# A change to a kernel

A Trainium2 kernel in Tile for eight cores. Each change is traced through the code before it is run; then its result is given, and at the end why.

## The inputs

From the reference program:

~~~python
D_MODEL = 2048
BATCH = 1
SEQ = 256
DEPTH = 1
SSM_EXPAND = 2
D_INNER = SSM_EXPAND * D_MODEL
SSM_HEAD_DIM = 64
SSM_HEADS = D_INNER // SSM_HEAD_DIM
SSM_GROUPS = 8
SSM_HEADS_PER_GROUP = SSM_HEADS // SSM_GROUPS
SSM_STATE = 128
SSM_CONV = 4
SSM_CHUNK = 256
D_XBC = D_INNER + 2 * SSM_GROUPS * SSM_STATE
ATTN_HEAD_DIM = 128
ATTN_HEADS = D_MODEL // ATTN_HEAD_DIM
D_ATTN = ATTN_HEADS * ATTN_HEAD_DIM
MOBA_BLOCK = 256
MOBA_TOPK = 3
MOBA_QCHUNK = 32
REL_BUCKETS = 32
REL_MAX_DIST = 128
D_FF = 5632
FFN_CONV = 3
EPS = 1e-6
IN_SPLITS = (D_INNER, D_XBC, SSM_HEADS, D_ATTN, D_ATTN, D_ATTN, 2 * D_MODEL)
D_IN_PROJ = sum(IN_SPLITS)
kernel_name = "hybrid_ssd_moba_convffn"
_drawn_inputs = setup_float32
def setup_float32(seed: int = 0) -> dict:
    key = jax.random.key(0)
    ks = jax.random.split(key, 24)
    f32 = jnp.float32
    def nrm(k, shape, scale):
        return jax.random.normal(k, shape, f32) * scale
    dt0 = jnp.exp(jax.random.uniform(ks[5], (DEPTH, SSM_HEADS), f32, math.log(1e-3), math.log(1e-1)))
    return {
        "x": nrm(ks[0], (BATCH, SEQ, D_MODEL), 1.0),
        "attn_norm_w": 1.0 + nrm(ks[1], (DEPTH, D_MODEL), 0.02),
        "w_in": nrm(ks[2], (DEPTH, D_MODEL, D_IN_PROJ), D_MODEL ** -0.5),
        "b_gate": nrm(ks[3], (DEPTH, 2 * D_MODEL), 0.02),
        "ssm_conv_w": nrm(ks[4], (DEPTH, SSM_CONV, D_XBC), SSM_CONV ** -0.5),
        "ssm_conv_b": nrm(ks[6], (DEPTH, D_XBC), 0.02),
        "ssm_dt_bias": dt0 + jnp.log(-jnp.expm1(-dt0)),
        "ssm_a_log": jnp.log(jax.random.uniform(ks[7], (DEPTH, SSM_HEADS), f32, 1.0, 16.0)),
        "ssm_d": 1.0 + nrm(ks[8], (DEPTH, SSM_HEADS), 0.1),
        "ssm_norm_w": 1.0 + nrm(ks[9], (DEPTH, D_INNER), 0.02),
        "q_norm_w": 1.0 + nrm(ks[10], (DEPTH, ATTN_HEAD_DIM), 0.02),
        "k_norm_w": 1.0 + nrm(ks[11], (DEPTH, ATTN_HEAD_DIM), 0.02),
        "rel_bias": nrm(ks[12], (REL_BUCKETS, ATTN_HEADS), 0.5),
        "w_ssm_out": nrm(ks[13], (DEPTH, D_INNER, D_MODEL), D_INNER ** -0.5),
        "w_attn_out": nrm(ks[14], (DEPTH, D_ATTN, D_MODEL), D_ATTN ** -0.5),
        "w_out": nrm(ks[15], (DEPTH, D_MODEL, D_MODEL), D_MODEL ** -0.5),
        "ffn_norm_w": 1.0 + nrm(ks[16], (DEPTH, D_MODEL), 0.02),
        "w_up": nrm(ks[17], (DEPTH, D_MODEL, 2 * D_FF), D_MODEL ** -0.5),
        "ffn_conv_w": nrm(ks[18], (DEPTH, FFN_CONV, 2 * D_FF), FFN_CONV ** -0.5),
        "ffn_conv_b": nrm(ks[19], (DEPTH, 2 * D_FF), 0.02),
        "w_down": nrm(ks[20], (DEPTH, D_FF, D_MODEL), D_FF ** -0.5),
    }
def setup_float32(seed=0):
    import zlib
    import numpy as np
    out = dict(_drawn_inputs(seed))
    spreads = {}
    factors = {'attn_norm_w': 3.18,
     'b_gate': 8.0,
     'ssm_conv_b': 3.889,
     'ssm_norm_w': 5.463,
     'q_norm_w': 8.0,
     'k_norm_w': 8.0,
     'ffn_norm_w': 4.356,
     'ffn_conv_b': 4.303,
     'ssm_d': 42.442}
    for name, (base, spread) in spreads.items():
        noise = np.random.default_rng([zlib.crc32(name.encode()), seed]).standard_normal(out[name].shape)
        drawn = base * np.exp(spread * noise) if base else spread * noise
        out[name] = __import__('jax').numpy.asarray(drawn.astype(out[name].dtype))
    for name, factor in factors.items():
        out[name] = (out[name] * factor).astype(out[name].dtype)
    return out
def setup_inputs():
    return {k: jnp.asarray(v).astype(jnp.bfloat16) for k, v in setup_float32(0).items()}
~~~

## The kernel

This version passes the check below. Parts that the changes do not touch are left out, as marked.

~~~python
import math
import ml_dtypes
import numpy as np
import concourse.bass as bass
from concourse import mybir
AX = ("core_a", "core_b", "hbm")
F32 = mybir.dt.float32
BF = mybir.dt.bfloat16
ACT = mybir.ActivationFunctionType
ALU = mybir.AluOpType
D = 2048
S = 256
KT = 16
NEG = -1e30
EPS = 1e-6
OFF_Z, OFF_X = 0, 4096
OFF_B, OFF_C = 8192, 9216
OFF_DT = 10240
OFF_Q = 10304
OFF_K, OFF_V = OFF_Q + 2048, OFF_Q + 4096
OFF_G = OFF_Q + 6144
GROUPS = [list(range(8))]
# ... lines 23 to 35 left out
def _bucket(dist):
    n = np.maximum(dist, 0)
    nf = np.maximum(n, 1).astype(np.float32)
    large = 16 + (np.log(nf / np.float32(16)) / np.float32(math.log(8)) * np.float32(16)).astype(np.int32)
    large = np.minimum(large, 31)
    return np.where(n < 16, n, large)
# ... lines 42 to 58 left out
def kernel(tc, ins, outs):
    nc = tc.nc
    V, A, P, T, SY = nc.vector, nc.scalar, nc.gpsimd, nc.tensor, nc.sync
# ... lines 62 to 66 left out
    def cols(w, off, n, stride):
        return w[0][:, bass.ds(ps_ * stride + off, n)].rearrange("(k p) n -> p k n", p=128)
    from contextlib import ExitStack
    with ExitStack() as root:
        root.enter_context(tc.manual_schedule(engines={mybir.EngineType.PE, mybir.EngineType.Activation, mybir.EngineType.DVE, mybir.EngineType.Pool, mybir.EngineType.SP}))
        const = root.enter_context(tc.tile_pool(name="const", bufs=1))
        wts = root.enter_context(tc.tile_pool(name="wts", bufs=1))
        exch = root.enter_context(tc.tile_pool(name="exch", bufs=1))
        keep = root.enter_context(tc.tile_pool(name="keep", bufs=1))
        dram = root.enter_context(tc.tile_pool(name="dram", bufs=1, space=bass.MemoryType.DRAM))
        pmm = root.enter_context(tc.tile_pool(name="pmm", bufs=4, space=bass.MemoryType.PSUM))
        paux = root.enter_context(tc.tile_pool(name="paux", bufs=4, space=bass.MemoryType.PSUM))
        def mm_ps(name):
            return pmm.tile([128, 512], F32, tag="mm", name=name)
        def aux_ps(name, dt=F32):
            return paux.tile([128, 512 if dt == F32 else 1024], dt, tag="aux", name=name)
        ph1 = ExitStack()
        p1 = ph1.enter_context(tc.tile_pool(name="p1", bufs=1))
        p0 = ph1.enter_context(tc.tile_pool(name="p0", bufs=1))
        wz = p1.tile([128, 256], BF, name="wz")
        V.memset(wz[:], 0.0)
        pw = paux.tile([128, 512], F32, tag="aux", name="ps_warm")
        for _ in range(14):
            T.matmul(pw[:, 0:256], lhsT=wz[:, 0:128], rhs=wz[:], start=True, stop=True)
        dum = p1.tile([128, 1], BF, name="dum")
        chain = []
        def after(inst, dep, why):
            tc.add_manual_dep(inst.ins, dep.ins.name, mybir.DependencyInfo(mybir.DependencyClass.Sync, mybir.DependencyReason.DATA), reason=why)
        def wdma(dst, src, depth=3):
            d = SY.dma_start(out=dst, in_=src)
            if len(chain) >= depth:
                after(d, chain[-depth], "bounded weight prefetch depth")
            chain.append(d)
            return d
        cbf = const.tile([128, 512], BF, name="cbf")
        ident, triu, ones, tmask = cbf[:, 0:128], cbf[:, 128:256], cbf[:, 256:384], cbf[:, 128:512]
        x = p0.tile([128, 2, D], BF, name="x", offset=0)
        xin = ins["x"][0].rearrange("(t p) n -> p t n", p=128)
        v1 = const.tile([16, 128], BF, name="v1")
        for t in range(2):
            A.dma_start(out=x[:, t, 0:512], in_=xin[:, t, 0:512])
        A.dma_start(out=v1[:], in_=ins["attn_norm_w"][0].rearrange("(k p) -> k p", p=128))
# ... lines 109 to 113 left out
        va = const.tile([6, 5, 128], BF, name="va")
        dtb = const.tile([128, 2, 8], BF, name="dtb")
        cw = ins["ssm_conv_w"][0]
        cb_ = ins["ssm_conv_b"][0]
        vc = const.tile([8, 128], BF, name="vc")
        qkb = const.tile([128, 2, 128], BF, name="qkb")
        tab = const.tile([64, 2], BF, name="tab")
        cbig = const.tile([128, 1408], BF, name="cbig")
        P.memset(cbig[32:64, 0:1024], 0.0)
        P.memset(cbig[64:128, 0:1024], 0.0)
        dcol = const.tile([128, 4], BF, name="dcol")
        sel, oh = cbig[:, 0:1024], cbig[0:64, 1024:1408]
        vg = const.tile([6, 128], BF, name="vg")
        xsl = p1.tile([128, 2, 256], BF, name="xsl")
        vb = const.tile([11, 4, 128], BF, name="vb")
# ... lines 129 to 164 left out
        def sdma(n):
            with nc.allow_non_contiguous_dma(reason="few tiny vectors"):
                for _ in range(min(n, len(smalls_))):
                    d, sr = smalls_.pop(0)
                    SY.dma_start(out=d, in_=sr)
        w_in = ins["w_in"]
        def wt(off, shape, name, dt=BF):
            return wts.tile(shape, dt, name=name, offset=off)
        w_dt = const.tile([128, KT, 8], BF, name="w_dt")
# ... lines 174 to 177 left out
        w_q = wt(40960, [128, KT, 256], "w_q")
        w_k = wt(49152, [128, KT, 256], "w_k")
# ... lines 180 to 209 left out
        xpad = p1.tile([128, 2, 4, 256], BF, name="xpad")
        onec = const.tile([128, 1], F32, name="onec")
        V.memset(onec[:], 1.0)
        mhalf = const.tile([128, 1], F32, name="mhalf")
        V.memset(mhalf[:], -0.5)
        spl = p1.tile([128, 2, 128], BF, name="spl")
        P.memset(spl[:], 0.0)
        P.memset(xpad[:], 0.0)
        def rsqrt(dst, src, n):
            P.tensor_tensor(dst, src, mhalf[:].to_broadcast([128, n]), ALU.pow)
        def hilo(dst, src):
            V.tensor_copy(dst[:, 0, :], src)
            V.tensor_tensor(dst[:, 1, :], src, dst[:, 0, :], ALU.subtract)
        def bcast(ps, hl, i):
            for part in range(2):
                T.matmul(ps, lhsT=hl[:, part, i:i + 1].to_broadcast([128, 128]), rhs=ident, start=(part == 0), stop=(part == 1))
        anw = const.tile([128, 16], F32, name="anw")
        ssq = p1.tile([128, 2, 2], F32, name="ssq")
        rx = p1.tile([128, 2], F32, name="rx")
        junk = p0.tile([128, 2, 1024], BF, name="junk", offset=8192)
        hT = p1.tile([128, KT, S], BF, name="hT")
# ... lines 231 to 247 left out
        def xs_part(k0, k1):
            for j in range(4):
                for k in range(k0, k1):
                    T.matmul(pxs[j][:, 0:S], lhsT=w_xs[:, k, j * 128:(j + 1) * 128], rhs=hT[:, k, :], start=(k == 0), stop=(k == KT - 1))
        def xs_quarter(q):
            xs_part(4 * q, 4 * q + 4)
# ... lines 254 to 270 left out
        rbx = p1.tile([128, S], F32, name="rbx")
        rxh = p1.tile([128, 2, 2], BF, name="rxh")
        hilo(rxh, rx[:])
        e1s = exch.tile([128, 8, 4, S], BF, name="e1s", offset=0)
        e1a = exch.tile([128, 8, 2, S], BF, name="e1a", offset=16384)
        ctx1 = tc.collective(replica_groups=GROUPS, shared_outs=[e1s[:], e1a[:]], sems=2)
        cc = ctx1.__enter__()
        xsT = p1.tile([128, 4, S], BF, name="xsT")
        bcT = p1.tile([128, 2, S], BF, name="bcT")
        vav = const.tile([128, 40], F32, name="vav")
        cvw = lambda k, j: vav[:, 8 * k + j:8 * k + j + 1]
        cvb = lambda j: vav[:, 32 + j:33 + j]
        def proj(w, ps):
            for k in range(KT):
                T.matmul(ps, lhsT=w(k), rhs=hT[:, k, :], start=(k == 0), stop=(k == KT - 1))
        def conv_a(ps):
            u0 = p1.tile([128, S], F32, tag="u0", name="u0", bufs=4)
            V.tensor_tensor(u0[:], ps, rbx[:], ALU.mult)
            return u0
        def conv_b(j, u0):
            acc = p1.tile([128, S], F32, tag="acc", name="acc", bufs=4)
            A.activation(acc[:], u0[:], ACT.Identity, bias=cvb(j), scale=cvw(3, j))
            return acc
        def conv_c(j, u0, acc):
            for sh in (1, 2, 3):
                V.scalar_tensor_tensor(acc[:, sh:S], u0[:, 0:S - sh], cvw(3 - sh, j), acc[:, sh:S], ALU.mult, ALU.add)
# ... lines 297 to 310 left out
        def conv_pair(js, us, accs, shs=(1, 2, 3)):
            for sh in shs:
                for j, u0, acc in zip(js, us, accs):
                    V.scalar_tensor_tensor(acc[:, sh:S], u0[:, 0:S - sh], cvw(3 - sh, j), acc[:, sh:S], ALU.mult, ALU.add)
        u = [None] * 6
        ac = [None] * 6
        dtr = p1.tile([128, 2, 8], F32, name="dtr")
        dt = p1.tile([128, 2, 8], F32, name="dt")
        dte = p1.tile([128, 2, 8], F32, name="dte")
        dtA = p1.tile([128, 2, 8], F32, name="dtA")
        aneg = p1.tile([128, 8], F32, name="aneg")
# ... lines 322 to 335 left out
        rx2 = p1.tile([128, 2], F32, name="rx2")
        acs = p1.tile([128, 2, 8], F32, name="acs")
        nacs = p1.tile([128, 2, 8], F32, name="nacs")
        res = p1.tile([128, 2, 8], F32, name="res")
        dtp = p1.tile([128, 2, 24], BF, name="dtp")
        def split3(dst, src):
            P.tensor_copy(dst[:, :, 0:8], src[:])
            P.tensor_tensor(res[:], src[:], dst[:, :, 0:8], ALU.subtract)
            P.tensor_copy(dst[:, :, 8:16], res[:])
            P.tensor_tensor(res[:], res[:], dst[:, :, 8:16], ALU.subtract)
            P.tensor_copy(dst[:, :, 16:24], res[:])
        split3(dtp, dtA)
        def small_acs():
            pac = aux_ps("ps_acs")
            T.matmul(pac[:, 0:24], lhsT=triu, rhs=dtp[:, 0, :], start=True, stop=True)
            T.matmul(pac[:, 24:48], lhsT=ones, rhs=dtp[:, 0, :], start=True, stop=False)
            T.matmul(pac[:, 24:48], lhsT=triu, rhs=dtp[:, 1, :], start=False, stop=True)
            V.tensor_reduce(acs[:], pac[:, 0:48].rearrange("p (t a h) -> p t h a", t=2, a=3), mybir.AxisListType.X, ALU.add)
            P.tensor_scalar(nacs[:], acs[:], -1.0, None, ALU.mult)
            split3(spl, acs)
        splT = p1.tile([128, S], BF, name="splT")
        def small_spl():
            psp = aux_ps("ps_spl", BF)
            for t in range(2):
                T.transpose(psp[:, 128 * t:128 * t + 128], spl[:, t, :], ident)
            V.tensor_copy(splT[:], psp[:, 0:S])
        def small_x(t):
            pxx = aux_ps(f"ps_X{t}", BF)
            for j in range(4):
                T.transpose(pxx[:, j * 128:(j + 1) * 128], xsT[:, j, t * 128:(t + 1) * 128], ident)
            for j in range(4):
                dst = xpad[:, t, j, :].rearrange("p (q e) -> p q e", q=4)[:, 0::3, :]
                src = pxx[:, j * 128:(j + 1) * 128].rearrange("p (q e) -> p q e", q=2)
                V.tensor_tensor(dst, src, dt[:, t, 2 * j:2 * j + 2].unsqueeze(2).to_broadcast([128, 2, 64]), ALU.mult)
        cbt = p1.tile([128, 384], BF, name="cbt")
        def small_cb():
            pcb = aux_ps("ps_cb")
            T.matmul(pcb[:, 0:256], lhsT=bcT[:, 0, 0:128], rhs=bcT[:, 1, :], start=True, stop=True)
            T.matmul(pcb[:, 256:384], lhsT=bcT[:, 0, 128:256], rhs=bcT[:, 1, 128:256], start=True, stop=True)
            V.tensor_tensor(cbt[:], pcb[:, 0:384], tmask, ALU.mult)
        tabb = const.tile([64, 2, 128], BF, name="tabb")
        tz = p1.tile([128, 2, 384], BF, name="tz")
        tzd = dram.tile([2, 128 * 384], BF, name="tzd")
        bt = p1.tile([128, 2, 256], BF, name="bt")
        nrw = const.tile([128, 8], F32, name="nrw")
        dcf = const.tile([128, 4], F32, name="dcf")
        wbc = const.tile([128, 2, 128], F32, name="wbc")
        nrmw = lambda j: nrw[:, j:j + 1]
        def small_tz():
            for h in range(2):
                P.tensor_copy(tabb[:, h, :], tab[:, h:h + 1].to_broadcast([64, 128]))
            for h in range(2):
                ptz = aux_ps(f"ps_tz{h}")
                T.matmul(ptz[:, 0:384], lhsT=tabb[:, h, :], rhs=oh, start=True, stop=True)
                V.tensor_copy(tz[:, h, :], ptz[:, 0:384])
            for h in range(2):
                P.dma_start(out=tzd[h].rearrange("(p n) -> p n", p=128), in_=tz[:, h, :])
            for h in range(2):
                P.dma_start(out=bt[:, h, :], in_=tzd[h, 127:127 + 128 * 383].rearrange("(p r) -> p r", r=383)[:, 0:256])
        def small_vc():
            pvc = aux_ps("ps_vc", BF)
            T.transpose(pvc[:, 0:4], vc[0:4, :], ident[0:4, 0:4])
            V.tensor_copy(nrw[:, 0:4], pvc[:, 0:4])
            V.tensor_copy(dcf[:], dcol[:])
            V.tensor_scalar(wbc[:, 0, :], qkb[:, 0, :], 128.0 ** -0.5, None, ALU.mult)
            V.tensor_copy(wbc[:, 1, :], qkb[:, 1, :])
        yz = p0.tile([128, 4, S], F32, name="yz", offset=6144)
        ex = p0.tile([128, 8, 384], BF, name="ex", offset=0)
        mx = p0.tile([128, 8, 384], BF, name="mx", offset=10240)
        def decay(h):
            pa = aux_ps(f"ps_al{h}")
            T.matmul(pa[:, 0:256], lhsT=sel[:, h * 128:(h + 1) * 128], rhs=splT[:], start=True, stop=True)
            dm = p1.tile([128, 384], F32, tag="dm", name="dm", bufs=2)
            for t, (a, b) in enumerate(((0, 256), (256, 384))):
                src = pa[:, 0:256] if t == 0 else pa[:, 128:256]
                if h in (1, 4, 7):
                    A.activation(dm[:, a:b], src, ACT.Relu, bias=acs[:, t, h:h + 1], scale=-1.0)
                else:
                    V.tensor_scalar(dm[:, a:b], src, nacs[:, t, h:h + 1], 0.0, ALU.add, ALU.min)
            A.activation(ex[:, h, :], dm[:], ACT.Exp, scale=-1.0 if h in (1, 4, 7) else 1.0)
        def decay_m(h):
            eng = P if h in (5, 7) else V
            eng.tensor_tensor(mx[:, h, :], ex[:, h, :], cbt[:], ALU.mult)
        qs = p1.tile([128, 2, 4], F32, name="qs")
        sqj = p1.tile([128, 128], BF, name="sqj")
        qn = [p1.tile([128, 4, 128], F32, name=f"qn{t}") for t in range(2)]
        qhl = [p1.tile([128, 2, 4, 128], BF, name=f"qhl{t}") for t in range(2)]
        qkT = p1.tile([128, 2, 4, S], BF, name="qkT")
        vtok = p1.tile([128, 2, 256], BF, name="vtok")
        pqk = [None, None]
        def tokproj(t, w, ps, k0=0, k1=KT):
            for k in range(k0, k1):
                T.matmul(ps, lhsT=hT[:, k, t * 128:(t + 1) * 128], rhs=w[:, k, :], start=(k == 0), stop=(k == KT - 1))
        def qk_sq(t, h):
            A.activation(sqj[:], pqk[t][:, h * 128:(h + 1) * 128], ACT.Square, accum_out=qs[:, t, h:h + 1])
        qr = p1.tile([128, 2, 4], F32, name="qr")
        def qk_pow(t):
            V.tensor_scalar(qs[:, t, :], qs[:, t, :], rx2[:, t:t + 1], EPS, ALU.mult, ALU.add)
            rsqrt(qr[:, t, :], qs[:, t, :], 4)
        def qk_apply(t):
            V.tensor_scalar(qr[:, t, :], qr[:, t, :], rx[:, t:t + 1], None, ALU.mult)
            for h in range(4):
                V.scalar_tensor_tensor(qn[t][:, h, :], pqk[t][:, h * 128:(h + 1) * 128], qr[:, t, h:h + 1], wbc[:, h // 2, :], ALU.mult, ALU.mult)
            A.activation(qhl[t][:, 0], qn[t][:], ACT.Copy)
        def qk_lo(t, eng=V):
            eng.tensor_tensor(qhl[t][:, 1], qn[t][:], qhl[t][:, 0], ALU.subtract)
        def qk_T(t):
            ptq = aux_ps(f"ps_qT{t}", BF).rearrange("p (a h n) -> p a h n", a=2, h=4)
            for a in range(2):
                for h in range(4):
                    T.transpose(ptq[:, a, h, :], qhl[t][:, a, h, :], ident)
            for a in range(2):
                dst = qkT[:, a, :, t * 128:(t + 1) * 128]
                if t == 1 and a == 0:
                    A.activation(dst, ptq[:, a], ACT.Copy)
                else:
                    V.tensor_copy(dst, ptq[:, a])
        ysq = p1.tile([128, 4, S], BF, name="ysq")
        yg = p1.tile([128, 4, S], BF, name="yg")
        def ssm_y(j):
            py = aux_ps(f"ps_y{j}")
            for q in range(2):
                h = 2 * j + q
                T.matmul(py[:, 0:256], lhsT=xpad[:, 0, j, q * 128:(q + 1) * 128], rhs=mx[:, h, 0:256], start=(q == 0), stop=False)
                T.matmul(py[:, 128:256], lhsT=xpad[:, 1, j, q * 128:(q + 1) * 128], rhs=mx[:, h, 256:384], start=False, stop=(q == 1))
            V.scalar_tensor_tensor(yz[:, j, :], xsT[:, j, :], dcf[:, j:j + 1], py[:, 0:256], ALU.mult, ALU.add)
        def ssm_y2(j):
            V.tensor_tensor(yz[:, j, :], yz[:, j, :], sz[:, j, :], ALU.mult)
            A.activation(ysq[:, j, :], yz[:, j, :], ACT.Square)
        sz = p1.tile([128, 4, S], BF, name="sz")
        pz = [mm_ps(f"ps_z{j}") for j in range(4)]
        def z_quarter(q):
            for j in range(4):
                for k in range(4 * q, 4 * q + 4):
                    T.matmul(pz[j][:, 0:S], lhsT=w_z[:, k, j * 128:(j + 1) * 128], rhs=hT[:, k, :], start=(k == 0), stop=(k == KT - 1))
        def proj_part(w, ps, k0, k1):
            for k in range(k0, k1):
                T.matmul(ps, lhsT=w[:, k, :], rhs=hT[:, k, :], start=(k == 0), stop=(k == KT - 1))
# ... lines 474 to 482 left out
        z_quarter(3)
        for j in range(4):
            V.tensor_tensor(yz[:, j, :], pz[j][:, 0:S], rbx[:], ALU.mult)
        small_x(0)
        small_x(1)
        small_spl()
        pb_ = mm_ps("ps_b")
        proj_part(w_b, pb_[:, 0:S], 0, 8)
        decay(0)
# ... lines 492 to 494 left out
        ac[4] = conv_b(4, u[4])
        decay(2)
        decay(3)
        small_tz()
        pc_ = mm_ps("ps_c")
        proj_part(w_c, pc_[:, 0:S], 0, 8)
        decay(4)
# ... lines 502 to 510 left out
        for j in range(4):
            A.activation(sz[:, j, :], yz[:, j, :], ACT.Silu)
        pqk[0] = mm_ps("ps_qk0")
        tokproj(0, w_q, pqk[0][:, 0:256])
        tokproj(0, w_k, pqk[0][:, 256:512])
        small_cb()
        small_vc()
        for h in range(8):
            decay_m(h)
        for h in range(4):
            qk_sq(0, h)
        qk_pow(0)
        pqk[1] = mm_ps("ps_qk1")
        tokproj(1, w_q, pqk[1][:, 0:256])
        for j in range(4):
            ssm_y(j)
            if j >= 1:
                ssm_y2(j - 1)
        ssm_y2(3)
        tokproj(1, w_k, pqk[1][:, 256:512])
        for h in range(4):
            qk_sq(1, h)
        pv = mm_ps("ps_v")
        tokproj(0, w_v, pv[:, 0:256], 0, 8)
        pyn = aux_ps("ps_yn")
        for t in range(2):
            for j in range(4):
                T.matmul(pyn[:, t:t + 1], lhsT=ysq[:, j, t * 128:(t + 1) * 128], rhs=ones[:, 0:1], start=(j == 0), stop=(j == 3))
        ryc = p1.tile([128, 2], F32, name="ryc")
        V.tensor_scalar(ryc[:], pyn[:, 0:2], 1.0 / 512, EPS, ALU.mult, ALU.add)
        rsqrt(ryc[:], ryc[:], 2)
        tokproj(0, w_v, pv[:, 0:256], 8, 16)
        qk_pow(1)
        qk_apply(0)
        ryh = p1.tile([128, 2, 2], BF, name="ryh")
        hilo(ryh, ryc[:])
        qk_apply(1)
        qk_lo(0)
        tokproj(1, w_v, pv[:, 256:512])
        pry = aux_ps("ps_ry")
        for t in range(2):
            bcast(pry[:, t * 128:(t + 1) * 128], ryh, t)
        qk_lo(1, P)
        for j in range(4):
            V.scalar_tensor_tensor(yg[:, j, :], yz[:, j, :], nrmw(j), pry[:, 0:S], ALU.mult, ALU.mult)
        inc_s = cc.remote_dma_broadcast_einops(e1s[:], yg[:], remote_sem=cc.sems[0], repeat="R p m f -> S p R m f")
        for t in range(2):
            A.activation(vtok[:, t, :], pv[:, 256 * t:256 * t + 256], ACT.Copy, scale=rx[:, t:t + 1])
        w_so = wt(0, [128, 32, 256], "w_so")
        w_ao = wt(16384, [128, 16, 256], "w_ao")
        w_o = wt(24576, [128, 16, 256], "w_o")
        w_u1 = wt(32768, [128, 16, 768], "w_u1")
        w_u2 = wt(75776, [128, 16, 384], "w_u2")
        w_u0 = wt(88064, [128, 16, 256], "w_u0")
        kpn = lambda w: w[0].rearrange("(k p) n -> p k n", p=128)
        for q in range(4):
            wdma(w_so[:, 8 * q:8 * q + 8, :], kpn(ins["w_ssm_out"])[:, 8 * q:8 * q + 8, :])
        for q in range(2):
            wdma(w_ao[:, 8 * q:8 * q + 8, :], kpn(ins["w_attn_out"])[:, 8 * q:8 * q + 8, :])
        for q in range(2):
            wdma(w_o[:, 8 * q:8 * q + 8, :], kpn(ins["w_out"])[:, 8 * q:8 * q + 8, :])
        w_up = ins["w_up"]
        ucol = lambda off, n: w_up[0][:, bass.ds(ps_ * 704 + off, n)].rearrange("(k p) n -> p k n", p=128)
        up_chunks = []
        for q in range(2):
            up_chunks.append((w_u0[:, 8 * q:8 * q + 8, :], ucol(5632, 256)[:, 8 * q:8 * q + 8, :]))
        for q in range(2):
            up_chunks.append((w_u1[:, 8 * q:8 * q + 8, 0:320], ucol(0, 320)[:, 8 * q:8 * q + 8, :]))
        for q in range(4):
            up_chunks.append((w_u1[:, 4 * q:4 * q + 4, 320:768], ucol(5632 + 256, 448)[:, 4 * q:4 * q + 4, :]))
        for q in range(4):
            up_chunks.append((w_u2[:, 4 * q:4 * q + 4, :], ucol(320, 384)[:, 4 * q:4 * q + 4, :]))
        def up_load(n, gate_inst=None, depth=2):
            for i in range(n):
                d_ = wdma(*up_chunks.pop(0), depth=depth)
                if i == 0 and gate_inst is not None:
                    after(d_, gate_inst, "the exchange goes first")
        gate = keep.tile([128, 2, 2, S], BF, name="gate")
        hbg = const.tile([128, 4], F32, name="hbg")
        fnc = const.tile([128, 2], F32, name="fnc")
        fnw = lambda j: fnc[:, j:j + 1]
        def small_vg():
            pvg = aux_ps("ps_vg", BF)
            T.transpose(pvg[:, 0:6], vg[:], ident[0:6, 0:6])
            A.activation(hbg[:], pvg[:, 0:4], ACT.Copy, scale=0.5)
            A.activation(fnc[:], pvg[:, 4:6], ACT.Copy)
        def gate_part(ps, b, m, k0, k1):
            for k in range(k0, k1):
                T.matmul(ps[:, 0:S], lhsT=w_g[:, b, k, m * 128:(m + 1) * 128], rhs=hT[:, k, :], start=(k == 0), stop=(k == KT - 1))
        def gate_mm(b, m):
            ps = mm_ps(f"ps_g{b}{m}")
            proj(lambda k: w_g[:, b, k, m * 128:(m + 1) * 128], ps[:, 0:S])
            return ps
        def gate_post(b, m, ps):
            gr = p1.tile([128, S], F32, tag="u0", name="gr", bufs=4)
            V.tensor_tensor(gr[:], ps[:, 0:S], rbx[:], ALU.mult)
            A.activation(gr[:], gr[:], ACT.Tanh, bias=hbg[:, 2 * b + m:2 * b + m + 1], scale=0.5)
            P.tensor_scalar(gate[:, b, m, :], gr[:], 0.5, 0.5, ALU.mult, ALU.add)
        ao = p1.tile([128, 2, S], BF, name="ao")
# ... lines 610 to 613 left out
        def scores(h):
            sc[h] = aux_ps(f"ps_sc{h}")
            qh, kh = qkT[:, 0, h, :], qkT[:, 0, 2 + h, :]
            ql, kl = qkT[:, 1, h, :], qkT[:, 1, 2 + h, :]
            for (o0, o1, q0, k1) in segs:
                T.matmul(sc[h][:, o0:o1], lhsT=qh[:, q0:q0 + 128], rhs=kh[:, 0:k1], start=True, stop=False)
                T.matmul(sc[h][:, o0:o1], lhsT=qh[:, q0:q0 + 128], rhs=kl[:, 0:k1], start=False, stop=False)
                T.matmul(sc[h][:, o0:o1], lhsT=ql[:, q0:q0 + 128], rhs=kh[:, 0:k1], start=False, stop=False)
                T.matmul(sc[h][:, o0:o1], lhsT=ident, rhs=bt[:, h, 256 - k1:256], start=False, stop=True)
        def softmax(h):
            pr = p1.tile([128, 384], BF, tag="pr", name="pr", bufs=2)
            st = p1.tile([128, 6], F32, tag="st", name="st", bufs=2)
            for t, (a, b) in enumerate(((0, 128), (128, 384))):
                V.tensor_reduce(st[:, t:t + 1], sc[h][:, a:b], mybir.AxisListType.X, ALU.max, negate=True)
                A.activation(pr[:, a:b], sc[h][:, a:b], ACT.Exp, bias=st[:, t:t + 1], accum_out=st[:, 2 + t:3 + t])
            prs[h] = (pr, st)
        def softmax2(h):
            pr, st = prs[h]
            V.reciprocal(st[:, 4:6], st[:, 2:4])
            for t, (a, b) in enumerate(((0, 128), (128, 384))):
                V.tensor_scalar(pr[:, a:b], pr[:, a:b], st[:, 4 + t:5 + t], None, ALU.mult)
        def probs_T(h):
            pr = prs[h][0]
            ppt = aux_ps(f"ps_pT{h}", BF)
            for b in range(3):
                T.transpose(ppt[:, b * 128:(b + 1) * 128], pr[:, b * 128:(b + 1) * 128], ident)
            prT[h] = p1.tile([128, 384], BF, tag="prT", name="prT", bufs=2)
            V.tensor_copy(prT[h][:], ppt[:, 0:384])
        def attn_out(h):
            po = aux_ps(f"ps_o{h}")
            T.matmul(po[:, 0:256], lhsT=vtok[:, 0, h * 128:(h + 1) * 128], rhs=prT[h][:, 0:256], start=True, stop=False)
            T.matmul(po[:, 128:256], lhsT=vtok[:, 1, h * 128:(h + 1) * 128], rhs=prT[h][:, 256:384], start=False, stop=True)
            return A.activation(ao[:, h, :], po[:, 0:256], ACT.Copy)
        HV = 128
        NA = 160
        half = lambda hf: slice(hf * HV, hf * HV + HV)
        pop = {}
        def out_ssm(hf, m, k0=0, k1=32):
            if k0 == 0:
                pop[hf, m] = mm_ps(f"ps_op{hf}{m}")
            for k in range(k0, k1):
                T.matmul(pop[hf, m][:, 0:128], lhsT=w_so[:, k, m * 128:(m + 1) * 128], rhs=e1s[:, k // 4, k % 4, half(hf)], start=(k == 0), stop=(k == 31))
        xres = keep.tile([128, 2, S], F32, name="xres")
        vbv = const.tile([128, 64], F32, name="vbv")
        fcw = lambda k, j: vbv[:, 16 * k + j:16 * k + j + 1]
        fcb = lambda j: vbv[:, 48 + j:49 + j]
        def small_late():
            pxr = aux_ps("ps_xr", BF)
            for m in range(2):
                for t in range(2):
                    T.transpose(pxr[:, m * 256 + t * 128:m * 256 + t * 128 + 128], xsl[:, t, m * 128:(m + 1) * 128], ident)
            A.activation(xres[:], pxr[:, 0:512].rearrange("p (m n) -> p m n", m=2), ACT.Copy)
            pvb = aux_ps("ps_vb", BF)
            for k in range(4):
                T.transpose(pvb[:, 16 * k:16 * k + 11], vb[:, k, :], ident[0:11, 0:11])
            A.activation(vbv[:].rearrange("p (k j) -> p k j", k=4)[:, :, 0:11], pvb[:, 0:64].rearrange("p (k j) -> p k j", k=4)[:, :, 0:11], ACT.Copy)
        small_vg()
        small_late()
        g00 = mm_ps("ps_g00")
        gate_part(g00, 0, 0, 0, 10)
        qk_T(0)
# ... lines 675 to 686 left out
        probs_T(1)
        g11 = mm_ps("ps_g11")
        for k in range(8):
            T.matmul(g11[:, 0:S], lhsT=w_g[:, 1, k, 128:256], rhs=hT[:, k, :], start=(k == 0), stop=False)
        attn_out(0)
        last_ao = attn_out(1)
        inc_a = cc.remote_dma_broadcast_einops(e1a[:], ao[:], remote_sem=cc.sems[1], repeat="R p m f -> S p R m f")
        up_load(3, last_ao)
        for k in range(8, KT):
            T.matmul(g11[:, 0:S], lhsT=w_g[:, 1, k, 128:256], rhs=hT[:, k, :], start=False, stop=(k == KT - 1))
# ... lines 697 to 705 left out
        p2 = root.enter_context(tc.tile_pool(name="p2", bufs=1, reuse_waits="tile"))
        e2 = [p2.tile([128, 8, 2, HV], BF, name=f"e2{i}") for i in range(2)]
        e3 = [[p2.tile([128, 8, HV], BF, name=f"e3{i}{m}") for m in range(2)] for i in range(2)]
        e3s = [p2.tile([128, 8, 2], BF, name=f"e3s{i}") for i in range(2)]
        ctx2 = tc.collective(replica_groups=GROUPS, shared_outs=[e2[0][:], e2[1][:], e3[0][0][:], e3[0][1][:], e3[1][0][:], e3[1][1][:], e3s[0][:], e3s[1][:]], sems=8)
        cc = ctx2.__enter__()
        ypay = [p2.tile([128, 2, HV], BF, name=f"ypay{i}") for i in range(2)]
        hpay = [p2.tile([128, 2, HV], BF, name=f"hpay{i}") for i in range(2)]
        spay = [p2.tile([128, 2], BF, name=f"spay{i}") for i in range(2)]
        x1 = keep.tile([128, 2, S], F32, name="x1")
        x1h = p2.tile([128, 2, 2, S], BF, name="x1h")
        def x1_split(hf):
            P.tensor_copy(x1h[:, 0, :, half(hf)], x1[:, :, half(hf)])
            P.tensor_tensor(x1h[:, 1, :, half(hf)], x1[:, :, half(hf)], x1h[:, 0, :, half(hf)], ALU.subtract)
        HB = "R p m f -> S p R m f"
        sqx = p2.tile([128, 2, S], BF, name="sqx")
        def out_attn(hf):
            for m in range(2):
                for k in range(16):
                    T.matmul(pop[hf, m][:, 128:256], lhsT=w_ao[:, k, m * 128:(m + 1) * 128], rhs=e1a[:, k // 2, k % 2, half(hf)], start=(k == 0), stop=(k == 15))
                t1 = p2.tile([128, HV], F32, tag="t1", name="t1", bufs=2)
                t2 = p2.tile([128, HV], F32, tag="t2", name="t2", bufs=2)
                V.tensor_tensor(t1[:], pop[hf, m][:, 0:128], gate[:, 0, m, half(hf)], ALU.mult)
                V.tensor_tensor(t2[:], pop[hf, m][:, 128:256], gate[:, 1, m, half(hf)], ALU.mult)
                last = V.tensor_tensor(ypay[hf][:, m, :], t1[:], t2[:], ALU.add)
            inc = cc.remote_dma_broadcast_einops(e2[hf][:], ypay[hf][:], remote_sem=cc.sems[hf], repeat=HB)
            up_load(2 if hf == 0 else 3, last)
            cc.wait_inc(cc.sems[hf], inc, acquire=[e2[hf][:]])
        def out_w(hf):
            for m in range(2):
                ps = aux_ps(f"ps_wo{hf}{m}")
                for k in range(16):
                    T.matmul(ps[:, 0:128], lhsT=w_o[:, k, m * 128:(m + 1) * 128], rhs=e2[hf][:, k // 2, k % 2, :], start=(k == 0), stop=(k == 15))
                V.tensor_tensor(x1[:, m, half(hf)], ps[:, 0:128], xres[:, m, half(hf)], ALU.add)
                last_h = V.tensor_scalar(hpay[hf][:, m, :], x1[:, m, half(hf)], fnw(m), None, ALU.mult)
                A.activation(sqx[:, m, half(hf)], x1[:, m, half(hf)], ACT.Square)
                inc = cc.remote_dma_broadcast_einops(e3[hf][m][:], hpay[hf][:, m, :], remote_sem=cc.sems[4 + 2 * hf + m], repeat="R p f -> S p R f")
                if m == 1:
                    up_load(2, last_h)
                cc.wait_inc(cc.sems[4 + 2 * hf + m], inc, acquire=[e3[hf][m][:]])
            return last_h
        def out_stat(hf):
            pq = aux_ps(f"ps_sx{hf}")
            for m in range(2):
                T.matmul(pq[:, 0:1], lhsT=sqx[:, m, half(hf)], rhs=ones[:, 0:1], start=(m == 0), stop=(m == 1))
            V.tensor_copy(spay[hf][:, 0:1], pq[:, 0:1])
            V.tensor_tensor(spay[hf][:, 1:2], pq[:, 0:1], spay[hf][:, 0:1], ALU.subtract)
            inc = cc.remote_dma_broadcast_einops(e3s[hf][:], spay[hf][:], remote_sem=cc.sems[2 + hf], repeat="R p f -> S p R f")
            cc.wait_inc(cc.sems[2 + hf], inc, acquire=[e3s[hf][:]])
        rb = p2.tile([128, S], F32, name="rb")
        ssx = p2.tile([128, 2], F32, name="ssx")
        rbh = [p2.tile([128, 2, 1], BF, name=f"rbh{i}") for i in range(2)]
        def out_r(hf):
            c = ssx[:, hf:hf + 1]
            V.tensor_reduce(c, e3s[hf][:], mybir.AxisListType.XY, ALU.add)
            V.tensor_scalar(c, c, 1.0 / D, EPS, ALU.mult, ALU.add)
            rsqrt(c, c, 1)
            hilo(rbh[hf], c)
        def out_rb(hf):
            prb = aux_ps(f"ps_rb{hf}")
            bcast(prb[:, 0:128], rbh[hf], 0)
            A.activation(rb[:, half(hf)], prb[:, 0:128], ACT.Copy)
# ... lines 768 to 775 left out
        e4 = [[exch.tile([128, 8, 3, HV], BF, name=f"e4{i}{p}", offset=12288 * i + 6144 * p) for p in range(2)] for i in range(2)]
        e5 = p2.tile([128, 8, 256], BF, name="e5")
        e5a = p2.tile([128, 8, NA], BF, name="e5a")
        e5b = p2.tile([128, 8, 256 - NA], BF, name="e5b")
        apay = [[p2.tile([128, 3, HV], BF, name=f"apay{i}{p}") for p in range(2)] for i in range(2)]
        for i in range(2):
            P.memset(apay[i][0][64:128, 2, :], 0.0)
        pb = p2.tile([128, 11, S + 2], F32, name="pb")
        P.memset(pb[:, :, 0:2], 0.0)
        JO = (0, 6, 1, 7, 5, 8, 2, 9, 3, 10, 4)
        PIECE = {0: (0, 0), 1: (0, 1), 5: (0, 2), 2: (1, 0), 3: (1, 1), 4: (1, 2)}
        sg = {}
        upv = {}
        def up_mm(hf, i, mid=None):
            j = JO[i]
            ps = mm_ps(f"ps_u{hf}_{j}") if i % 2 == 0 else aux_ps(f"ps_u{hf}_{j}")
            for i_, k in enumerate(list(range(0, KT, 2)) + list(range(1, KT, 2))):
                if i_ == 14 and mid is not None:
                    mid()
                if j in (6, 7):
                    lw = w_u0[:, k, (j - 6) * 128:(j - 5) * 128]
                elif j in (2, 3, 4):
                    lw = w_u2[:, k, (j - 2) * 128:(j - 1) * 128]
                else:
                    o_ = {0: 0, 1: 128, 5: 256, 8: 384, 9: 512, 10: 640}[j]
                    lw = w_u1[:, k, o_:o_ + 128]
                T.matmul(ps[:, 0:HV], lhsT=lw, rhs=e3[hf][k % 2][:, k // 2, :], start=(i_ == 0), stop=(i_ == KT - 1))
            return ps
        def up_post(hf, i, ps):
            j = JO[i]
            o = 2 + hf * HV
            V.tensor_tensor(pb[:, j, o:o + HV], ps[:, 0:HV], rb[:, hf * HV:hf * HV + HV], ALU.mult)
            ua = p2.tile([128, HV], F32, tag="ua", name="ua", bufs=10)
            A.activation(ua[:], pb[:, j, o:o + HV], ACT.Identity, bias=fcb(j), scale=fcw(2, j))
            if j > 5:
                return ua, None
            ub = p2.tile([128, HV], F32, tag="ub", name="ub", bufs=4)
            A.activation(ub[:], pb[:, j, o - 1:o - 1 + HV], ACT.Copy, scale=fcw(1, j))
            return ua, ub
        def up_post2(hf, i, ua):
            j = JO[i]
            o = 2 + hf * HV
            ua, ub = ua
            V.scalar_tensor_tensor(ua[:], pb[:, j, o - 2:o - 2 + HV], fcw(0, j), ua[:], ALU.mult, ALU.add)
            if ub is None:
                V.scalar_tensor_tensor(ua[:], pb[:, j, o - 1:o - 1 + HV], fcw(1, j), ua[:], ALU.mult, ALU.add)
            else:
                P.tensor_tensor(ua[:], ua[:], ub[:], ALU.add)
            if j < 5:
                g = p2.tile([128, HV], F32, tag="sg", name="sg", bufs=4)
                A.activation(g[:], ua[:], ACT.Silu)
                sg[hf, j] = g
                if j > 1:
                    pc, sl = PIECE[j]
                    P.tensor_tensor(apay[hf][pc][:, sl, :], g[:], upv.pop((hf, j))[:], ALU.mult)
                    if j == 4:
                        send_act(hf, pc)
            elif j > 7:
                upv[hf, j - 6] = ua
            elif j > 5:
                pc, sl = PIECE[j - 6]
                P.tensor_tensor(apay[hf][pc][:, sl, :], sg[hf, j - 6][:], ua[:], ALU.mult)
            else:
                g = p2.tile([128, HV], F32, tag="sg", name="sg", bufs=4)
                A.activation(g[0:64, :], ua[0:64, :], ACT.Silu)
                up = p2.tile([128, HV], F32, tag="up5", name="up5", bufs=2)
                A.activation(up[0:64, :], ua[64:128, :], ACT.Copy)
                P.tensor_tensor(apay[hf][0][0:64, 2, :], g[0:64, :], up[0:64, :], ALU.mult)
                send_act(hf, 0)
        def send_act(hf, pc):
            inc = cc.remote_dma_broadcast_einops(e4[hf][pc][:], apay[hf][pc][:], remote_sem=cc.sems[2 * hf + pc], repeat=HB)
            cc.wait_inc(cc.sems[2 * hf + pc], inc, acquire=[e4[hf][pc][:]])
        pend = []
        pend2 = []
        def drain(n_keep):
            while len(pend) > n_keep:
                hf, i, ps = pend.pop(0)
                pend2.append((hf, i, up_post(hf, i, ps)))
                if len(pend2) > 3:
                    up_post2(*pend2.pop(0))
        for i in range(3):
            pend.append((0, i, up_mm(0, i)))
        out_r(0)
        out_rb(0)
        pend.append((0, 3, up_mm(0, 3)))
        drain(2)
        last_h = out_w(1)
        w_d0 = wt(57344, [128, 6, 6, 256], "w_d0")
        w_d1 = wt(0, [128, 2, 6, 256], "w_d1")
        wdv = ins["w_down"][0].rearrange("(c r) n -> c r n", c=8)
        for dst, c0, cn in ((w_d0, 0, 6), (w_d1, 6, 2)):
            for c in range(cn):
                d_ = wdma(dst[:, c, 0:2, :], wdv[c0 + c, 0:256, :].rearrange("(j p) n -> p j n", p=128), depth=6)
                if c0 + c == 0:
                    after(d_, last_h, "keep the fabric free for the x1 exchange")
                wdma(dst[:, c, 2:5, :], wdv[c0 + c, 320:704, :].rearrange("(j p) n -> p j n", p=128), depth=6)
            wdma(dst[0:64, :, 5, :], wdv[c0:c0 + cn, 256:320, :].rearrange("c p n -> p c n"), depth=6)
            P.memset(dst[64:128, :, 5, :], 0.0)
        drain(1)
        pend.append((0, 4, up_mm(0, 4, mid=lambda: out_stat(1))))
        drain(1)
        pend.append((0, 5, up_mm(0, 5)))
        drain(1)
        x1_split(1)
        held = [(1, 0, up_mm(1, 0))]
        drain(1)
        out_r(1)
        ctx2.__exit__(None, None, None)
        ctx3 = tc.collective(replica_groups=GROUPS, shared_outs=[e4[0][0][:], e4[0][1][:], e4[1][0][:], e4[1][1][:], e5[:], e5a[:], e5b[:]], sems=7)
        cc = ctx3.__enter__()
        held.append((1, 1, up_mm(1, 1)))
        held.append((1, 2, up_mm(1, 2)))
        drain(0)
        for i in range(6, 11):
            pend.append((0, i, up_mm(0, i)))
            if i == 7:
                out_rb(1)
            drain(1)
            if i == 8:
                pend += held
        for i in range(3, 11):
            pend.append((1, i, up_mm(1, i)))
            drain(1)
        drain(0)
        while pend2:
            up_post2(*pend2.pop(0))
        order = [(r, j) for j in (0, 1, 5, 2, 3, 4) for r in range(8)]
        outv = out[0].rearrange("p (r f) -> p r f", r=8)
        def down(hf, c0, c1, po, dst, sem):
# ... lines 905 to 910 left out
            for n_, (r, j) in enumerate(order):
                wd = w_d0[:, r] if r < 6 else w_d1[:, r - 6]
                pc, sl = PIECE[j]
                T.matmul(po[:, 0:c1 - c0], lhsT=e4[hf][pc][:, r, sl, :], rhs=wd[:, j, c0:c1], start=False, stop=(n_ == 47))
            ob = p2.tile([128, c1 - c0], BF, name=f"ob{hf}{c0}")
            A.activation(ob[:], po[:, 0:c1 - c0], ACT.Copy)
            inc = cc.remote_dma_broadcast_einops(dst[:], ob[:], remote_sem=cc.sems[sem], repeat="R p f -> S p R f")
            cc.wait_inc(cc.sems[sem], inc, acquire=[dst[:]])
            with nc.allow_non_contiguous_dma(reason="column pieces of the output"):
                SY.dma_start(out=outv[ts_, :, c0:c1], in_=dst[:])
        down(0, 0, 256, mm_ps("ps_dn0"), e5, 4)
        down(1, 0, NA, mm_ps("ps_dn1"), e5a, 5)
        down(1, NA, 256, mm_ps("ps_dn2"), e5b, 6)
        ctx3.__exit__(None, None, None)
~~~

## The check

Each version is built for the chip and then run in the instruction-level simulator with its race detector on. The run must end, and the outputs must be finite and agree with the reference within bounds. A version can fail by a data race, a semaphore race, a deadlock, NaN or inf, wrong values, a read of memory that it has not written, or a refusal by the build. The simulator fills memory that was never written with NaN and refuses most reads of bytes that still belong to an earlier tile. Tile gives a tile its slot at its first write; tiles of one tag take their slots in the order in which the code first writes them, while other ready work may be reordered; a deadlock over slots is found when the kernel is built.

## Change 1, to the kernel above

~~~diff
--- before.py
+++ after.py
@@ -408,11 +408,11 @@
             dm = p1.tile([128, 384], F32, tag="dm", name="dm", bufs=2)
             for t, (a, b) in enumerate(((0, 256), (256, 384))):
                 src = pa[:, 0:256] if t == 0 else pa[:, 128:256]
-                if h in (1, 4, 7):
+                if h in (1, 4):
                     A.activation(dm[:, a:b], src, ACT.Relu, bias=acs[:, t, h:h + 1], scale=-1.0)
                 else:
                     V.tensor_scalar(dm[:, a:b], src, nacs[:, t, h:h + 1], 0.0, ALU.add, ALU.min)
-            A.activation(ex[:, h, :], dm[:], ACT.Exp, scale=-1.0 if h in (1, 4, 7) else 1.0)
+            A.activation(ex[:, h, :], dm[:], ACT.Exp, scale=-1.0 if h in (1, 4) else 1.0)
         def decay_m(h):
             eng = P if h in (5, 7) else V
             eng.tensor_tensor(mx[:, h, :], ex[:, h, :], cbt[:], ALU.mult)
@@ -483,9 +483,9 @@
         z_quarter(3)
         for j in range(4):
             V.tensor_tensor(yz[:, j, :], pz[j][:, 0:S], rbx[:], ALU.mult)
+        small_spl()
         small_x(0)
         small_x(1)
-        small_spl()
         pb_ = mm_ps("ps_b")
         proj_part(w_b, pb_[:, 0:S], 0, 8)
         decay(0)
@@ -495,7 +495,6 @@
         ac[4] = conv_b(4, u[4])
         decay(2)
         decay(3)
-        small_tz()
         pc_ = mm_ps("ps_c")
         proj_part(w_c, pc_[:, 0:S], 0, 8)
         decay(4)
@@ -513,21 +512,24 @@
         pqk[0] = mm_ps("ps_qk0")
         tokproj(0, w_q, pqk[0][:, 0:256])
         tokproj(0, w_k, pqk[0][:, 256:512])
+        pqk[1] = mm_ps("ps_qk1")
+        tokproj(1, w_q, pqk[1][:, 0:256], 0, 8)
         small_cb()
         small_vc()
+        small_tz()
         for h in range(8):
             decay_m(h)
         for h in range(4):
             qk_sq(0, h)
         qk_pow(0)
-        pqk[1] = mm_ps("ps_qk1")
-        tokproj(1, w_q, pqk[1][:, 0:256])
+        tokproj(1, w_q, pqk[1][:, 0:256], 8, 16)
+        tokproj(1, w_k, pqk[1][:, 256:512], 0, 8)
         for j in range(4):
             ssm_y(j)
             if j >= 1:
                 ssm_y2(j - 1)
         ssm_y2(3)
-        tokproj(1, w_k, pqk[1][:, 256:512])
+        tokproj(1, w_k, pqk[1][:, 256:512], 8, 16)
         for h in range(4):
             qk_sq(1, h)
         pv = mm_ps("ps_v")
@@ -552,7 +554,7 @@
             bcast(pry[:, t * 128:(t + 1) * 128], ryh, t)
         qk_lo(1, P)
         for j in range(4):
-            V.scalar_tensor_tensor(yg[:, j, :], yz[:, j, :], nrmw(j), pry[:, 0:S], ALU.mult, ALU.mult)
+            last_yg = V.scalar_tensor_tensor(yg[:, j, :], yz[:, j, :], nrmw(j), pry[:, 0:S], ALU.mult, ALU.mult)
         inc_s = cc.remote_dma_broadcast_einops(e1s[:], yg[:], remote_sem=cc.sems[0], repeat="R p m f -> S p R m f")
         for t in range(2):
             A.activation(vtok[:, t, :], pv[:, 256 * t:256 * t + 256], ACT.Copy, scale=rx[:, t:t + 1])
@@ -565,13 +567,13 @@
         kpn = lambda w: w[0].rearrange("(k p) n -> p k n", p=128)
         for q in range(4):
             wdma(w_so[:, 8 * q:8 * q + 8, :], kpn(ins["w_ssm_out"])[:, 8 * q:8 * q + 8, :])
-        for q in range(2):
-            wdma(w_ao[:, 8 * q:8 * q + 8, :], kpn(ins["w_attn_out"])[:, 8 * q:8 * q + 8, :])
-        for q in range(2):
-            wdma(w_o[:, 8 * q:8 * q + 8, :], kpn(ins["w_out"])[:, 8 * q:8 * q + 8, :])
+        d_ao, d_o = kpn(ins["w_attn_out"]), kpn(ins["w_out"])
+        wdma(w_ao[:, 0:8, :], d_ao[:, 0:8, :])
+        after(wdma(w_ao[:, 8:16, :], d_ao[:, 8:16, :]), last_yg, "the exchange goes first")
+        wdma(w_o[:, 0:8, :], d_o[:, 0:8, :])
         w_up = ins["w_up"]
         ucol = lambda off, n: w_up[0][:, bass.ds(ps_ * 704 + off, n)].rearrange("(k p) n -> p k n", p=128)
-        up_chunks = []
+        up_chunks = [(w_o[:, 8:16, :], d_o[:, 8:16, :])]
         for q in range(2):
             up_chunks.append((w_u0[:, 8 * q:8 * q + 8, :], ucol(5632, 256)[:, 8 * q:8 * q + 8, :]))
         for q in range(2):
@@ -782,7 +784,7 @@
             P.memset(apay[i][0][64:128, 2, :], 0.0)
         pb = p2.tile([128, 11, S + 2], F32, name="pb")
         P.memset(pb[:, :, 0:2], 0.0)
-        JO = (0, 6, 1, 7, 5, 8, 2, 9, 3, 10, 4)
+        JO = (0, 6, 1, 7, 5, 8, 9, 10, 2, 3, 4)
         PIECE = {0: (0, 0), 1: (0, 1), 5: (0, 2), 2: (1, 0), 3: (1, 1), 4: (1, 2)}
         sg = {}
         upv = {}
@@ -805,7 +807,7 @@
             j = JO[i]
             o = 2 + hf * HV
             V.tensor_tensor(pb[:, j, o:o + HV], ps[:, 0:HV], rb[:, hf * HV:hf * HV + HV], ALU.mult)
-            ua = p2.tile([128, HV], F32, tag="ua", name="ua", bufs=10)
+            ua = p2.tile([128, HV], F32, tag="ua", name="ua", bufs=14)
             A.activation(ua[:], pb[:, j, o:o + HV], ACT.Identity, bias=fcb(j), scale=fcw(2, j))
             if j > 5:
                 return ua, None
@@ -874,28 +876,23 @@
         drain(1)
         pend.append((0, 4, up_mm(0, 4, mid=lambda: out_stat(1))))
         drain(1)
-        pend.append((0, 5, up_mm(0, 5)))
-        drain(1)
         x1_split(1)
-        held = [(1, 0, up_mm(1, 0))]
-        drain(1)
+        for i in range(5, 8):
+            pend.append((0, i, up_mm(0, i)))
+            drain(1)
         out_r(1)
         ctx2.__exit__(None, None, None)
         ctx3 = tc.collective(replica_groups=GROUPS, shared_outs=[e4[0][0][:], e4[0][1][:], e4[1][0][:], e4[1][1][:], e5[:], e5a[:], e5b[:]], sems=7)
         cc = ctx3.__enter__()
-        held.append((1, 1, up_mm(1, 1)))
-        held.append((1, 2, up_mm(1, 2)))
-        drain(0)
-        for i in range(6, 11):
-            pend.append((0, i, up_mm(0, i)))
-            if i == 7:
+        for i in range(8):
+            pend.append((1, i, up_mm(1, i)))
+            if i == 1:
                 out_rb(1)
             drain(1)
-            if i == 8:
-                pend += held
-        for i in range(3, 11):
-            pend.append((1, i, up_mm(1, i)))
-            drain(1)
+        for hf in range(2):
+            for i in range(8, 11):
+                pend.append((hf, i, up_mm(hf, i)))
+                drain(1)
         drain(0)
         while pend2:
             up_post2(*pend2.pop(0))
~~~

### Trace

1. Hunks, in the diff's order:
 - `decay`: h=7 leaves the Activation Relu path for the VectorE path (reads `nacs`, writes `dm`, Exp scale 1.0).
 - `small_spl()` moves ahead of `small_x(0)` and `small_x(1)` (tag "aux").
 - `small_tz()` moves after `small_vc()` (writes `tabb`, `tz`, `tzd`, `bt`).
 - `pqk[1]` (tag "mm") is taken earlier and its two projections are cut at k=8.
 - `last_yg` names the last write of `yg`.
 - The second `w_ao` load waits on `last_yg`. The second half of `w_o` becomes the first entry of `up_chunks`.
 - `JO` is reordered; tag "ua" goes from 10 to 14 slots.
 - The final up-projection schedule loses `held` and runs hf0 i 0-7, hf1 i 0-7, hf0 i 8-10, hf1 i 8-10.

2. `decay(7)`. The new path computes min(pa + nacs, 0), then Exp with scale 1.0. The old path computed relu(acs - pa), then Exp with scale -1. With nacs = -acs from `P.tensor_scalar(nacs[:], acs[:], -1.0, ...)`, both are the same number. There is one PSUM tensor input, which VectorE may read, and the scalar is a [128,1] operand. This closes.

3. `small_spl` earlier. It reads `spl`, filled by `split3(spl, acs)` in `small_acs`, whose call is among lines left out and unchanged. Nothing in `small_x` writes `spl` or `splT`. `decay(0)` still follows. Both sides use short-lived aux tiles.

4. `pqk[1]`. Is the first group cleared midway? TensorE order is now w_q k 0-7, w_q k 8-15, w_k k 0-7, w_k k 8-15. The Trainium skill (PSUM) states that a matmul with first_mm clears the bits of the whole 2 KiB bank and not the data. w_k's start comes at k=0, after the last w_q matmul, so no open group of that bank is cut. Its later matmuls find their own columns' bits set and add. The other matmuls in between use other tiles, so other banks. The fourth "mm" tile counted from `pb_` needs only a `pz` slot, and those were read by the `yz` multiplies earlier. Sound.

5. `small_tz` later. `bt` is first read in `scores`, whose definition and calls come after `inc_s`. `tab` and `oh` are loaded earlier. The Pool writes and DMAs carry tile dependencies, so the move only delays.

6. The gate on `last_yg`. Could SP wait on something that itself waits on SP? `yg` needs `yz`, `nrw` and `pry`. Their weights are requested before this point. The `hilo(ryh, ...)` and `rsqrt` lines precede it too. No cycle shows.

7. `up_chunks` counts. Old list: 2 (`w_u0`) + 2 (`w_u1` 0:320) + 4 (`w_u1` 320:768) + 4 (`w_u2`) = 12. New list: 1 + 12 = 13. Each `up_load(n)` pops exactly n. Calls printed: `up_load(3, last_ao)` gives 3; `up_load(2 if hf == 0 else 3, last)` in `out_attn` gives 2 + 3; `up_load(2, last_h)` in `out_w`, only at m == 1, gives 2 + 2. The sum is 12.

8. Could the lines left out pop a thirteenth? `out_w(1)` is printed; `out_attn` for both halves and `out_w(0)` lie in omitted lines. Both halves must run once, since `x1`, `e2[hf]` and `e3[hf]` of both are used. The old list held 12 entries, and those calls already empty it; another call of fixed n would pop from an empty list and stop the old build. The diff alters no call of `up_load`. So 12 of 13 are popped.

9. Which one is left? Pops run in order: w_o half, w_u0 ×2, w_u1 first part ×2, w_u1 second part ×4, then w_u2 q=0,1,2. That is 1+2+2+4+3 = 12. The entry `w_u2[:, 12:16, :]` with `ucol(320, 384)[:, 12:16, :]` is never requested. No other printed line writes `w_u2`.

10. Who reads it? `up_mm` for j in (2, 3, 4) uses `lw = w_u2[:, k, (j - 2) * 128:(j - 1) * 128]` with k over all of 0..15. In the new `JO`, i=8 is j=2. The k order is 0,2,...,14, then 1,3,...,15, so k=12 is the seventh matmul of `up_mm(0, 8)`, and LDWEIGHTS there reads bytes of `w_u2` never written under that name. `w_u2` lies at offset 75776 for 12288 bytes of `wts`, and k 12-15 is its last 3072. Whether an earlier weight lay there or nothing did, the checker refuses either kind of read.

11. Is the w_o half itself early enough? `out_w(0)` reads it after the first `up_load(3, ...)`, which pops it first. Closed.

12. New `JO`. j=8,9,10 store `upv` before j=2,3,4 pop it; j=0,6 and 1,7 keep their order, and j=5 sends piece 0 after both. Piece 1 goes at j=4, the last. hf0's column halo in `pb` is posted before hf1's for every j. `ub` holds three pending plus the new one, equal to its 4 slots.

13. Does `send_act(0, 0)` land in the right collective? Posts before ctx3 are 0..6, so post2 has reached i=3. Post2 of i=4 comes with post of (0, 7), after `cc = ctx3.__enter__()`. `out_rb(1)` precedes the post of (1, 0). Both hold.

14. "ua" slots. Numbered in post order, tiles 5-7 and 13-15 are held in `upv` when tile 19 (hf1, j=2) is written; with 16-18 pending that makes 10 live of 14. Slots drawn from free ones suffice. Strict rotation would make tile 19 want tile 5's slot, whose reader comes in post2 of tile 16, after it; Tile is described as allocating from a free pool, so this stays a lesser risk of a build deadlock.

15. Weighing. The missing last `w_u2` quarter happens on every schedule: the first faulty read is expected in `up_mm(0, 8)` at k=12, ahead of any NaN in an output. The slot question in step 14 is only possible. The forecast is a read of memory never written or still belonging to an earlier weight.

Verdict before the run: it reads memory that it has not written, or goes out of bounds (chance of passing: 4 in 100).

### Result

The version read memory that it had not written, or went out of bounds.

~~~text
concourse.bass_interp.WorkerFailure: Worker process crashed during simulation: 1 (exit code 1), 2 (exit code 1), 4 (exit code 1), 5 (exit code 1), 6 (exit code 1), 7 (exit code 1), 8 (exit code 1)
Worker 1 raised RuntimeError: Attempt to read data for sbuf tensor w_u2_946 (id: 105) accessed memory that's uninitialized
(The other workers' errors are in this exception's `raised`, and on stderr.)
~~~

## Trying a fix

Steps 7 to 10 found this fault. The message's `w_u2_946` is the tile `w_u2`, whose last quarter, k 12 to 15, stays queued as the thirteenth entry of `up_chunks` because the calls request 12; `uninitialized` matches that unwritten quarter. Worker 1's message gives no k.

~~~diff
--- before.py
+++ after.py
@@ -694,5 +694,5 @@
         last_ao = attn_out(1)
         inc_a = cc.remote_dma_broadcast_einops(e1a[:], ao[:], remote_sem=cc.sems[1], repeat="R p m f -> S p R m f")
-        up_load(3, last_ao)
+        up_load(4, last_ao)
         for k in range(8, KT):
             T.matmul(g11[:, 0:S], lhsT=w_g[:, 1, k, 128:256], rhs=hT[:, k, :], start=False, stop=(k == KT - 1))
~~~

The calls now pop 4 + 2 + 3 + 2 + 2 = 13 entries, so all of `w_u2` is requested and no pop meets an empty list. The first call adds the `w_o` half to the three chunks it took before the change, so each later call takes its old chunks. No space is added. A fault behind the first one, chiefly the `ua` slots of step 14, remains possible; the build passing that point makes it unlikely. Chance of passing: 88 in 100.

The patched version passed the check.

The run confirms the patched version passes in the simulator; it was not run on a chip. One more pop requests the last `w_u2` quarter, so the patch cures the fault. The first call again takes the three chunks it took before the change, with the `w_o` half added, so fewer up-projection loads there is given up. Popping three in `out_w(1)` would also make the counts add up to 13. No hunk was tested alone.

## Why change 1 failed

The rule that decides the case is the check's: every byte that a matmul reads must have been written. The code supplies the rest, since only the fixed counts given to `up_load` empty `up_chunks`, in list order, and nothing at the end asks whether the list is empty. Before the change 12 entries met 12 pops.

A chip would be harmed (not run): no DMA brings those weights, so the matmuls for j = 2, 3 and 4 would multiply whatever bytes SBUF held there.

The trace in hindsight. The forecast was right. Steps 7 to 10 decided it, and they hold.

One step was stated more firmly than the print allows, 4: "The fourth "mm" tile counted from `pb_` needs only a `pz` slot". In print the tiles from `pb_` are `ps_b`, `ps_c`, `ps_qk0`, `ps_qk1`, so that is `ps_qk1`, as said; but between `pb_` and `pqk[1]` lines are left out, so the count rested partly on unseen lines. The conclusion is not contradicted.

Step 6 says that the weights `yg` needs "are requested before this point", but those loads are among the lines left out; the patched version keeps the gate on `last_yg` and passes, so no cycle arises there. Step 8 also rested on left-out calls, closed by the old list emptying at 12. The patched version, with one more pop, agrees.

Step 14's doubt over "ua" is settled for the build: the patched version keeps `bufs=14` and the new order, and passes.

To carry over. When a change adds an entry to a list of loads that fixed counts pop elsewhere, add up all the pops against the new length and find who reads the last entry.
